# A change to a kernel

A Trainium2 kernel in Tile. Each change is traced through the code before it is run; then its result is given, and at the end why.

## The inputs

From the reference program:

~~~python
D_MODEL = 1024
BATCH = 1
SEQ = 1024
DEPTH = 1
DEC_BATCH = 8
DEC_SEQ = 1
PAST_LEN = 4096
PAGE_SIZE = 128
H_A = 4
DH_A = 64
DV_A = 2 * DH_A
D_A = H_A * DV_A
H_B = 8
P_B = 64
D_B = H_B * P_B
G_B = 2
N_B = 128
CONV_B = D_B + 2 * G_B * N_B
H_C = 4
DK_C = 128
DV_C = 128
D_C = H_C * DV_C
CONV_C = 2 * H_C * DK_C + D_C
CONV_W = 4
D_MIX = D_A + D_B + D_C
IN_SPLITS = (2 * H_A * DH_A, 2 * H_A * DH_A, D_A, CONV_B, H_B, CONV_C, H_C, H_C, D_MIX)
N_IN = sum(IN_SPLITS)
REL_BUCKETS = 32
REL_MAX_DIST = 128
Q_BLOCK = 128
CHUNK = 64
EPS = 1e-6
POOL_NUM = 5
POOL_DEN = 4
kernel_name = 'hybrid_diffattn_ssd_gdn_decoder_step'
~~~

The reference program's inputs, by name, type and shape:

~~~text
x_prompt: float32 [1, 1024, 1024]
x_sample: float32 [8, 1, 1024]
c_prompt: float32 [1, 1024]
c_sample: float32 [8, 1024]
cache_k: float32 [1, 320, 128, 4, 128]
cache_v: float32 [1, 320, 128, 4, 128]
state_ssm: float32 [1, 8, 8, 64, 128]
state_ssm_conv: float32 [1, 8, 3, 1024]
state_gdn: float32 [1, 8, 4, 128, 128]
state_gdn_conv: float32 [1, 8, 3, 1536]
page_table: int32 [8, 32]
w_ada: float32 [1, 1024, 3072]
b_ada: float32 [1, 3072]
w_in: float32 [1, 1024, 5648]
w_out: float32 [1, 1536, 1024]
rel_bias: float32 [32, 4]
attn_lambda: float32 [1, 4, 64]
attn_subln_g: float32 [1, 128]
ssm_conv_w: float32 [1, 4, 1024]
ssm_conv_b: float32 [1, 1024]
ssm_dt_bias: float32 [1, 8]
ssm_A_log: float32 [1, 8]
ssm_D: float32 [1, 8]
ssm_norm_g: float32 [1, 512]
gdn_conv_w: float32 [1, 4, 1536]
gdn_dt_bias: float32 [1, 4]
gdn_A_log: float32 [1, 4]
gdn_norm_g: float32 [1, 128]
final_norm_g: float32 [1024]
~~~

## The kernel

This version passes the check below. Parts that the changes do not touch are left out, as marked.

~~~python
import math
from contextlib import ExitStack, contextmanager
import concourse.bass as bass
import concourse.tile as tile
from concourse import bass_isa, mybir
from concourse.masks import make_identity
from concourse._compat import with_exitstack
F32 = mybir.dt.float32
F32R = mybir.dt.float32r
BF16 = mybir.dt.bfloat16
I32 = mybir.dt.int32
AF = mybir.ActivationFunctionType
ALU = mybir.AluOpType
AX = mybir.AxisListType
PSUM = bass.MemoryType.PSUM
DRAM = bass.MemoryType.DRAM
P = 128
D = 1024
T = 1024
NT = T // P
NS = 8
NTOK = T + NS
CH = 344
# ... lines 24 to 30 stand in the diff
KG0 = 2
KG1 = 2
KB = 3
SF = [0.05, 0.70]
OB = 100
OS = 0
OE = 0
GF = .8
NL = 4
E_CMB = "v"
E_EM = "gv"
E_HT = "g"
E_O = "s"
E_WO = "v"
E_SX = "gv"
E_SA = "v"
E_SY = "gv"
E_VD = "g"
E_N = "s"
LEAD = 5
LQ = 2
HB = 1000
LB = 0
WB = 3
RA, RT, RB, RS, RO = "ps", "pt", "pj", "pj", "pj"
PSB = {"pj": 3, "ps": 2, "pt": 1, "pd": 1}
PA = [0,0,0,2000,0,0]
RG = "pj"
RD = "pd"
BW = 1.0
SW = 44.5
W1 = 6.0
W2 = 6.0
NU3 = 2
EX = 1
PQ = 4
NU = 12
NH = 11
EPS = 1e-6
NEG = -1.0e30
LAM_INIT = 0.8 - 0.6 * math.exp(0.0)
CQ, CK, CV, CX, CDT, CG, CB, CA, CZ = 0, 512, 1024, 1536, 2560, 2568, 4104, 4108, 4112
# ... lines 73 to 78 left out
def bl(ap, n):
    return ap.unsqueeze(len(ap.shape)).broadcast_to(list(ap.shape) + [n])
def bm(ap, n):
    return ap.unsqueeze(1).broadcast_to([ap.shape[0], n] + list(ap.shape[1:]))
@with_exitstack
def trunk_kernel(
    ctx, tc,
    x_prompt, x_sample, c_prompt, c_sample, cache_k, cache_v, state_ssm, state_ssm_conv,
    state_gdn, state_gdn_conv, page_table, w_ada, b_ada, w_in, w_out, rel_bias, attn_lambda,
# ... lines 88 to 90 left out
    gdn_conv_prompt, k_sample, v_sample, ssm_sample, ssm_conv_sample, gdn_sample, gdn_conv_sample,
):
    nc = tc.nc
    V, S, G, TE, SP = nc.vector, nc.scalar, nc.gpsimd, nc.tensor, nc.sync
    const = ctx.enter_context(tc.tile_pool(name="const", bufs=1))
# ... lines 96 to 101 stand in the diff
    def psum_pools(**sizes):
        banks.close()
        PS.clear()
        for n, b in sizes.items():
            PS[n] = banks.enter_context(tc.tile_pool(name=n, bufs=b, space=PSUM))
# ... lines 107 to 113 stand in the diff
    uid = [0]
    OFF = {}
    @contextmanager
    def boost(k):
        tc.cur_priority -= k
        yield
        tc.cur_priority += k
    KG = [KG0, KG1]
    def nm(s):
        uid[0] += 1
        return f"{s}_{uid[0]}"
    def unit(shape, dt=F32, n="u"):
        return up.tile(shape, dt, tag="u", name=nm(n))
    def half(shape=(P, 512), dt=F32, n="h"):
        return hp.tile(list(shape), dt, tag="h", name=nm(n))
    RING = {}
    rings = ["pm"]
    def bank(ring=None):
        r = ring or rings[-1]
        return PS[r].tile([P, 512], F32, tag="b", name=nm("b"))
    def small(shape, n, dt=F32, bufs=2):
        return sp.tile(shape, dt, tag=n, name=nm(n), bufs=bufs)
    def act(out, in_, func, bias=0.0, scale=1.0, accum=None):
        if accum is None:
            return S.activation(out, in_, func, bias=bias, scale=scale)
        return S.activation(out, in_, func, bias=bias, scale=scale, accum_out=accum)
    def tt(out, a, b, op):
        return V.tensor_tensor(out=out, in0=a, in1=b, op=op)
    EN = {"v": V, "g": G}
    def tte(e, out, a, b, op):
        return EN[e].tensor_tensor(out=out, in0=a, in1=b, op=op)
    def stt(out, a, s, b, op0, op1):
        return V.scalar_tensor_tensor(out=out, in0=a, scalar=s, in1=b, op0=op0, op1=op1)
    def rsqrt(out, ms, n):
# ... lines 148 to 150 left out
        act(out, t, AF.Exp, scale=-0.5)
        tt(t, out, out, ALU.mult)
        tt(t, t, ms, ALU.mult)
        V.tensor_scalar(out=t, in0=t, scalar1=-0.5, scalar2=1.5, op0=ALU.mult, op1=ALU.add)
# ... lines 155 to 157 left out
    def w_load(c0, queue=S):
        r = []
        for k0 in (0, 4):
            w32 = wp.tile([P, 4, P], F32, tag="w32", name=nm("w32"), bufs=2)
            queue.dma_start(out=w32, in_=w_in[0, k0 * P:(k0 + 4) * P, c0:c0 + P].rearrange("(k p) c -> p k c", p=P))
            r.append(w32)
        return r
    def w_split(w32, into=None):
        hi, lo = into or w_tiles()
        act(hi, w32, AF.Copy)
        G.tensor_tensor(out=lo, in0=w32, in1=hi.bitcast(F32), op=ALU.subtract)
        return [(hi[:, k], lo[:, k]) for k in range(4)]
    def w_split2(raw, into=None):
        r = []
        for i, w32 in enumerate(raw):
            r += w_split(w32, into and [t[:, 4 * i:4 * i + 4] for t in into])
        return r
    def w_tiles():
        hi = wp.tile([P, 4, P], F32R, tag="whi", name=nm("whi"), bufs=WB)
        lo = wp.tile([P, 4, P], F32R, tag="wlo", name=nm("wlo"), bufs=WB)
        return hi, lo
    raw = w_load(CQ, SP)
    c9 = unit([P, D], n="c9")
    SP.dma_start(out=c9[0:1, :], in_=c_prompt)
    SP.dma_start(out=c9[1:9, :], in_=c_sample)
# ... lines 183 to 185 left out
    def x_load(t):
        xt = unit([P, D], n="xt")
        SP.dma_start(out=xt[0:P if t < NT else NS],
                     in_=x_prompt[0, t * P:(t + 1) * P, :] if t < NT else x_sample.rearrange("b l d -> (b l) d"))
        xs_t.append(xt)
    for t in range(4):
        x_load(t)
    lead_w = [w_split2(raw)]
# ... lines 194 to 198 left out
    G.memset(ones, 1.0)
    triu = const.tile([P, P], F32, name="triu")
    G.memset(triu, 1.0)
    G.affine_select(out=triu, in_=triu, pattern=[[1, P]], compare_op=ALU.is_ge, fill=0.0,
                    base=0, channel_multiplier=-1)
    mk = half([P, 2, 2, P], n="mk")
    G.memset(mk, 0.0)
    for c in range(2):
        for kd in range(2):
            G.affine_select(out=mk[:, c, kd], in_=mk[:, c, kd], pattern=[[1, P]], compare_op=ALU.is_ge,
# ... lines 209 to 212 left out
    V.tensor_copy(masks, bm(mk[:, 0, 1], 4))
    NV = 110
    vrow = half([P, P], n="vrow")
    SP.dma_start(out=vrow[0:16], in_=b_ada[0, 0:2048].rearrange("(r p) -> r p", p=P))
    SP.dma_start(out=vrow[16:48], in_=ssm_conv_w[0].rearrange("i (t p) -> (i t) p", p=P))
    SP.dma_start(out=vrow[48:56], in_=ssm_conv_b[0].rearrange("(t p) -> t p", p=P))
    SP.dma_start(out=vrow[56:104], in_=gdn_conv_w[0].rearrange("i (t p) -> (i t) p", p=P))
    SP.dma_start(out=vrow[104:105], in_=attn_subln_g)
    SP.dma_start(out=vrow[105:109], in_=ssm_norm_g[0].rearrange("(t p) -> t p", p=P))
    SP.dma_start(out=vrow[109:110], in_=gdn_norm_g)
# ... lines 223 to 229 stand in the diff
    V.tensor_copy(vec, pst[:, 0:NV])
    V.tensor_scalar_mul(vec[:, 104:105], vec[:, 104:105], 1.0 - LAM_INIT)
    mixd = dr.tile([NTOK, 3 * 512], F32, name="mixd")
    qfd = dr.tile([4, P, T], F32, name="qfd")
    kfd = dr.tile([4, P, T], F32, name="kfd")
# ... lines 235 to 238 left out
    gd = dr.tile([9, D], F32, name="gd")
# ... lines 240 to 243 left out
    def drive(*streams):
        st = [[g, float(total), 0.0] for g, total in streams]
        while st:
            s = min(st, key=lambda e: e[2] / e[1])
            try:
                rings.append(RING.get(s[0], rings[-1]))
                with boost(OFF.get(s[0], 0)):
                    s[2] += next(s[0])
# ... lines 252 to 261 left out
    def chain(*gs):
        for g in gs:
            yield from g
# ... lines 265 to 268 left out
    G.memset(cT, 0.0)
# ... lines 270 to 273 left out
    G.memset(ss, 1.0)
    rst = const.tile([P, 9], F32, name="rst")
    def ada_load(q, tile):
        was = []
        for k0 in range(0, 8, 2):
            wa = tile()[:, 0:D].rearrange("p (k s c) -> p k s c", k=2, s=2)
            for i in range(2):
                SP.dma_start(out=wa[:, i], in_=w_ada[0, (k0 + i) * P:(k0 + i + 1) * P, 0:2048].rearrange(
                    "p (s f c) -> p f s c", s=2, f=4)[:, q])
            was.append(wa)
        return was
    def ada_mod(q, was):
        ps = bank()
# ... lines 287 to 295 left out
        tt(modT[:, :, ks], pt[:, 0:P].rearrange("p (s i r) -> p s i r", s=2, r=32)[:, :, :, 0:9],
           bl(vec[:, 0:16].rearrange("p (s k) -> p s k", s=2)[:, :, ks], 9), ALU.add)
        V.tensor_scalar_add(scT[:, ks], scT[:, ks], 1.0)
    junk = unit([P, 2, D], BF16, n="junk")
    def x_square(t):
        r = P if t < NT else NS
        if t % 2:
            V.tensor_tensor_reduce(out=junk[0:r, 1], in0=xs_t[t][0:r], in1=xs_t[t][0:r], scale=1.0, scalar=0.0,
# ... lines 304 to 306 left out
    def x_norm(a, b):
        V.tensor_scalar(out=ss[:, a:b], in0=ss[:, a:b], scalar1=1.0 / D, scalar2=EPS, op0=ALU.mult, op1=ALU.add)
# ... lines 309 to 312 left out
    def hx_tile():
        return hx.tile([P, NTOK], F32, tag="hx", name=nm("hx"))
    xT = [hx_tile() for _ in range(7)]
    xT.append(unit([P, NTOK], n="xT"))
    adas = [ada_load(q, hx_tile if q < 2 else lambda: unit([P, D], n="wa")) for q in range(2)]
# ... lines 318 to 356 left out
    def proj_fm(items, ws, extra=0):
# ... lines 358 to 361 left out
        ps = [bank("pj" if i < 2 else "pm") for i in range(LEAD)]
        for k in range(8):
            for i in range(LEAD):
                N, h0, sl = cols(i % 3, items[i // 3][2])
                hi, lo = ws[i // 3][k]
# ... lines 367 to 374 left out
        ps = ws[:-1] = []
        w = ws.pop()
        for j, (c0, sink, halo) in enumerate(items):
# ... lines 378 to 381 left out
            for n in range(LEAD % 3 if j == LEAD // 3 else 0, 3):
# ... lines 383 to 385 left out
                for k in range(8):
                    hi, lo = w[k]
# ... lines 388 to 411 left out
    SP.dma_start(out=w16[:, :, 0:8], in_=w_in[0, :, CDT:CDT + 8].rearrange("(k p) c -> p k c", p=P))
    SP.dma_start(out=w16[:, :, 8:16], in_=w_in[0, :, CB:CB + 8].rearrange("(k p) c -> p k c", p=P))
# ... lines 414 to 419 left out
    SP.dma_start(out=b16[:, 0:8], in_=ssm_dt_bias.broadcast_to([P, 8]))
    SP.dma_start(out=b16[:, 12:16], in_=gdn_dt_bias.broadcast_to([P, 4]))
    SP.dma_start(out=a16[:, 0:8], in_=ssm_A_log.broadcast_to([P, 8]))
    SP.dma_start(out=a16[:, 12:16], in_=gdn_A_log.broadcast_to([P, 4]))
# ... lines 424 to 427 left out
    def small_cols():
# ... lines 429 to 440 left out
        X = half([P, 9, 16], n="X")
# ... lines 442 to 446 left out
        act(Lp, Lp, AF.Exp, scale=-1.0)
# ... lines 448 to 463 left out
        V.tensor_scalar(out=m, in0=m, scalar1=1.0 / w, scalar2=EPS, op0=ALU.mult, op1=ALU.add)
# ... lines 465 to 476 left out
        V.tensor_reduce(out=m, in_=sq, axis=AX.X, op=ALU.add)
# ... lines 478 to 493 left out
    def k_item(h):
        kt = [None]
# ... lines 496 to 513 left out
    def v_item(h):
        vt = [None]
# ... lines 516 to 534 left out
    def sample_v():
        pst = bank()
        for h in range(4):
            TE.transpose(pst[0:NS, h * P:(h + 1) * P], vSf[:, h, :], ident)
        S.copy(vS, pst[0:NS, :])
        ST.dma_start(out=v_sample.rearrange("a b l h d -> (a b l) (h d)"), in_=vS)
# ... lines 541 to 564 left out
        for _ in range(3):
# ... lines 566 to 580 left out
    def attn_head(h, q, kT, vh):
        o = unit([P, 8, P], n="oA")
        sm = small([P, 8], "sm")
        def scores(i):
# ... lines 585 to 590 left out
            for m in range(2):
# ... lines 592 to 596 left out
                V.tensor_reduce(out=nmx[:, m:m + 1], in_=mx[:, m, 0:len(pieces)], axis=AX.X, op=ALU.max, negate=True)
# ... lines 598 to 603 left out
        def turn(i, e):
            wTs = []
            for j0 in range(0, i + 1, 4):
# ... lines 607 to 610 left out
                wT = ap_[0].tile([P, 4, P], F32, tag="wT", name=nm("wT"), bufs=NW)
                S.copy(wT[:, 0:nb, :], pt[:, 0:nb * P].rearrange("p (j q) -> p j q", q=P))
                wTs.append(wT)
            return wTs
        def weigh(i, wTs, rz):
# ... lines 616 to 618 left out
            if E_O == "s":
                act(o[:, i, :], po[:, 0:P], AF.Copy, scale=rz[:, 2:3])
# ... lines 621 to 625 left out
        for i in range(NT + 2):
            if i < NT:
                cur = scores(i)
                if i % 2:
                    q.pop(0)
                    g = 4 * h + i // 2 + 2
                    if g < 16:
                        q.append(q_load(g // 4, g % 4))
                yield i, 0.45 * (i + 1)
            if st2 is not None:
# ... lines 636 to 638 left out
            if st1 is not None:
# ... lines 640 to 645 left out
    G.memset(lsg, 1.0)
    pt32 = const.tile([1, NS * NPG], I32, name="pt32")
    SP.dma_start(out=pt32, in_=page_table.rearrange("b n -> (b n)").unsqueeze(0))
    V.tensor_scalar(out=pt32, in0=pt32, scalar1=0, scalar2=NPOOL - 1, op0=ALU.max, op1=ALU.min)
    regs = {}
    rb0 = small([P, 2, 4], "rb0", bufs=1)
    SP.dma_start(out=rb0[:, 0], in_=rel_bias[0:1, :].broadcast_to([P, 4]))
    SP.dma_start(out=rb0[:, 1], in_=rel_bias[31:32, :].broadcast_to([P, 4]))
    tt(rb0[:, 0], rb0[:, 0], rb0[:, 1], ALU.subtract)
# ... lines 655 to 657 left out
    G.memset(wz, 0.0)
# ... lines 659 to 661 left out
    def sample_q():
        t = half([NS, 4, P], n="qN")
        qkN.append(t)
# ... lines 665 to 668 left out
        SP.dma_start(out=qd, in_=t.rearrange("p h d -> p (h d)"))
    def sample_k():
        t = half([NS, 4, P], n="kN")
# ... lines 672 to 679 left out
        V.tensor_reduce(out=slf, in_=prod, axis=AX.X, op=ALU.add)
        tt(slf.rearrange("p (h m) -> p h m", m=2), slf.rearrange("p (h m) -> p h m", m=2), bl(rb0[0:NS, 0], 2), ALU.add)
        slfd = small([NS, NS, 8], "slfd", bufs=1)
        tt(slfd, bm(slf, NS), bl(ident[0:NS, 0:NS], 8), ALU.mult)
# ... lines 684 to 686 left out
    def page_numbers(src, i):
        with ExitStack() as es:
            if len(pages) >= PQ:
                es.enter_context(tc.issue_after(pages[-PQ].ins))
            _, r = nc.values_load_multi_w_load_instructions(
                pt32[0:1, i:i + 4], engines=[SP.engine], min_val=0, max_val=NPOOL - 1,
                skip_runtime_bounds_check_because="the page table is clamped to the pool when it is loaded")
        regs[src.tensor.name] = r
    def page(src, i, dst):
        if i % 4 == 0:
            page_numbers(src, i)
# ... lines 698 to 704 stand in the diff
        V.tensor_reduce(out=lg[:, 2 * g:2 * g + 2, :], in_=kt.rearrange("p j (a d) -> p j a d", d=64), axis=AX.X, op=ALU.add)
    def page_softmax(b, lg):
        l31 = lg[:, NPG - 1, :].rearrange("p (h m) -> p h m", m=2)
        tt(l31, l31, bl(fb, 2), ALU.add)
        mx = small([P, 8], "smx")
        V.tensor_reduce(out=mx, in_=lg.rearrange("p g a -> p a g"), axis=AX.X, op=ALU.max)
        tt(mx, mx, slfb[:, b, :], ALU.max)
        pmx = small([P, 8], "spm")
        G.partition_all_reduce(pmx, mx, channels=P, reduce_op=bass_isa.ReduceOp.max)
        tt(lg, lg, bm(pmx, NPG), ALU.subtract)
        act(lg, lg, AF.Exp)
        es = small([P, 8], "ses")
        tt(es, slfb[:, b, :], pmx, ALU.subtract)
        act(es, es, AF.Exp)
        sm = small([P, 8], "ssm")
        V.tensor_reduce(out=sm, in_=lg.rearrange("p g a -> p a g"), axis=AX.X, op=ALU.add)
        tot = small([P, 8], "sto")
        G.partition_all_reduce(tot, sm, channels=P, reduce_op=bass_isa.ReduceOp.add)
# ... lines 723 to 725 left out
        tt(lg, lg, bm(tot, NPG), ALU.mult)
        l4 = lg.rearrange("p g (h m) -> p g h m", m=2)
        if b > 0:
            G.memset(wz[:, :, 4 * b - 4:4 * b], 0.0)
        tt(wz[:, :, 4 * b:4 * b + 4], l4[:, :, :, 0], l4[:, :, :, 1], ALU.add)
        tt(es, es, tot, ALU.mult)
        e2 = es.rearrange("p (h m) -> p h m", m=2)
# ... lines 733 to 739 stand in the diff
    def v_mul():
        b, g, vt = vq.pop(0)
        for j in range(2):
            r = 2 * (g % 2) + j
            TE.matmul(pv[32 * r:32 * r + 32, :], wz[:, 2 * g + j, :], vt[:, j, :],
                      start=(b == 0 and g < 2), stop=(b == NS - 1 and g >= 14 and r > 0))
    def sample_attention():
        for b in range(NS + 1):
            if b < NS:
                qb = half(n="qb")
                SP.dma_start(out=qb, in_=qd[b:b + 1, :].broadcast_to([P, 512]))
                lg = small([P, NPG, 8], "lg")
            vg = 0
            for g in range(NPG // 2):
                if b < NS:
                    k_pages(b, qb, lg, g)
                    yield 2.4
                if b > 0:
                    want = 16 if b == NS else max(0, g - 2) * 16 // 13 + 1
                    while vg < min(16, g + 2 if b == NS else want + 1):
                        if len(vq) == VB:
# ... lines 761 to 769 left out
            if b < NS:
                page_softmax(b, lg)
                yield 4.0
        wd = small([NS, NS, 4], "wd", bufs=1)
        tt(wd, wself[0:NS], bl(ident[0:NS, 0:NS], 4), ALU.mult)
        TE.matmul(pv[0:32, :], wd, vS, start=False, stop=True)
        hm = small([P, 4], "hm", bufs=1)
        V.tensor_reduce(out=hm, in_=ident.rearrange("p (a h) -> p h a", h=4), axis=AX.X, op=ALU.add)
        sb = small([P, NS], "sb", bufs=1)
        V.tensor_reduce(out=sb, in_=ident.rearrange("p (j b h) -> p b j h", b=NS, h=4), axis=AX.XY, op=ALU.add)
        pvs = half(n="pvs")
        tt(pvs.rearrange("p (h d) -> p h d", d=P), pv.rearrange("p (h d) -> p h d", d=P), bl(hm, P), ALU.mult)
# ... lines 782 to 788 left out
    def silu_flush():
# ... lines 790 to 793 left out
        late_silu.clear()
    def conv_item(c0, wb, ws, ti, tj, done, flush, silu_bias=0.0):
        wv = [vec[:, wb + i * ws + ti:wb + i * ws + ti + 1] for i in range(4)]
        cur = [None]
        def sink(n, ps):
            if n == 0:
                cur[0] = unit([P, T], n="cy")
            y = cur[0]
            o = 3 if n else 0
            m = CH if n < 2 else CH - NS
            c0_ = n * CH
            act(y[:, c0_:c0_ + m], ps[:, o:o + m], AF.Copy, scale=wv[3])
            for i in range(3):
                s_ = 0 if n else 3 - i
                q = o - 3 + i + s_
                yv = y[:, c0_ + s_:c0_ + m]
                stt(yv, ps[:, q:q + m - s_], wv[i], yv, ALU.mult, ALU.add)
            if n == 2:
                V.tensor_copy(tail[:, tj, :], ps[:, o + m - 3:o + m + NS])
                late_silu.append((y, silu_bias, done))
                if flush:
                    silu_flush()
        return (c0, sink, 3)
    zS = const.tile([P, 12, NS], F32, name="zS")
    def z_item(j, silu):
# ... lines 819 to 822 left out
        def sink(n, ps):
            if n == 0:
                cur[0] = unit([P, NTOK], n="zf")
            S.copy(cur[0][:, n * CH:(n + 1) * CH], ps)
            if n == 2:
# ... lines 828 to 830 left out
                late_silu.append((cur[0], 0.0, done))
# ... lines 832 to 834 left out
    def ada_gate():
        psg = bank()
        for r in range(4):
            for kh in range(2):
                k = 4 * kh + r
                wa = unit([P, D], n="wg")
# ... lines 841 to 847 left out
        gb = unit([9, D], n="gb")
        LD.dma_start(out=gb, in_=b_ada[0:1, 2048:3072].broadcast_to([9, D]))
# ... lines 850 to 860 left out
    V.tensor_tensor(out=s16r, in0=ident[0:16, 0:8], in1=ident[0:16, 8:16], op=ALU.add)
# ... lines 862 to 864 left out
    G.memset(eye8, 0.0)
    for g in range(4):
        G.memset(eye8[32 * g:32 * g + 32].rearrange("p c i -> p (c i)")[:, g:256:36], 1.0)
    def gdn_head(h):
        qT, kT, vT = graw.pop(h)
        ssq = small([P, 2, 8], "ssq")
        kN = unit([P, 8, P], n="kN")
        vb = unit([P, 8, P], n="vb")
        bt_h = beta[:, 0:8, h]
        for hf in range(2):
            cs = slice(4 * hf, 4 * hf + 4)
            for j, src in enumerate((qT, kT, vT)):
# ... lines 877 to 881 left out
                if j < 2:
                    sq = half([P, 4, P], n="sq")
                    act(sq, p3, AF.Square)
                    V.tensor_reduce(out=ssq[:, j, cs], in_=sq, axis=AX.X, op=ALU.add)
                if j == 1:
                    S.copy(kN[:, cs, :], p3)
                if j == 2:
                    tt(vb[:, cs, :], p3, bl(bt_h[:, cs], P), ALU.mult)
# ... lines 890 to 901 left out
        tt(bs, lnr[:, 1], gch, ALU.subtract)
        f2 = small([P, 2, 8], "f2")
        act(f2, rl, AF.Exp)
        V.tensor_scalar_mul(f2[:, 0], f2[:, 0], -1.0)
        f1 = f2[:, 1]
        fkd = small([P, 8], "fkd")
        tt(fkd, gt[:, :, 12 + h], bs, ALU.add)
        act(fkd, fkd, AF.Exp)
        kb = unit([P, 8, P], n="kb")
        tt(kb, kN, bl(f2[:, 0], P), ALU.mult)
        G.tensor_tensor(out=kN, in0=kN, in1=bl(fkd, P), op=ALU.mult)
        nr = small([P, 2, 2, 8], "nr")
        nrr = small([P, 2, 8], "nrr", F32R)
        V.tensor_copy(nrr, rl)
        V.tensor_copy(nr[:, :, 0], nrr.bitcast(F32))
        tt(nr[:, :, 1], rl, nrr.bitcast(F32), ALU.subtract)
        pt = bank()
        for kd in range(2):
            TE.transpose(pt[0:16, kd * P:(kd + 1) * P], nr[:, kd].rearrange("p a c -> p (a c)"), ident)
        rt = small([16, 2, P], "rt", F32R, bufs=1)
        V.tensor_copy(rt, pt[0:16, 0:256].rearrange("p (k l) -> p k l", l=P))
        LT = unit([P, 8, P], n="LT")
        AT = unit([P, 8, P], n="AT")
        yield 1.0
        for c2 in range(4):
# ... lines 927 to 941 left out
            tt(LT[:, 2 * c2:2 * c2 + 2, :], k4[:, :, 0], em[:, :, 0], ALU.mult)
            tt(AT[:, 2 * c2:2 * c2 + 2, :], k4[:, :, 1], em[:, :, 1], ALU.mult)
            yield 1.5
        for b in range(4):
            bsl = slice(32 * b, 32 * b + 32)
            S.dma_start(out=invd[0, h, b].rearrange("c s l -> s c l"), in_=LT[bsl, :, bsl])
        Dm = unit([P, 32, 32], n="Dm")
        for g in range(4):
            ld = S.dma_start(out=Dm[32 * g:32 * g + 32], in_=invd[0, h].rearrange("b c s l -> (b c) s l"))
        Uf = unit([P, 8, P], n="Uf")
        U = half([P, 16, 32], n="U")
        T64 = half([96, 8, 64], n="T64")
        with tc.issue_after(ld.ins):
            G.memset(Uf, 0.0)
            G.memset(T64[0:32, :, 32:64], 0.0)
        G.tensor_copy(out=U[:, 0:8], in_=eye8)
        yield W1
        for j in range(31):
            n, m = 31 - j, j // 4 + 1
            tv = U[:, 8:16].rearrange("p a b -> p (a b)")[:, 0:m * n].rearrange("p (c i) -> p c i", i=n)
            tt(tv, bl(U[:, 0:m, j], n), bm(Dm[:, j, j + 1:32], m), ALU.mult)
            tt(U[:, 0:m, j + 1:32], U[:, 0:m, j + 1:32], tv, ALU.subtract)
            yield 0.5
        for g in range(4):
            S.dma_start(out=invd[1, h].rearrange("b c (i g) l -> (b c) g i l", g=4)[:, g], in_=U[32 * g:32 * g + 32, 0:8])
        for b in range(4):
            bsl = slice(32 * b, 32 * b + 32)
            S.dma_start(out=Uf[bsl, :, bsl], in_=invd[1, h, b].rearrange("c s l -> s c l"))
        yield W2
        for hf in range(2):
            pt = bank()
            cs = slice(4 * hf, 4 * hf + 4)
            for i in range(4):
                TE.transpose(pt[:, i * P:(i + 1) * P], Uf[:, 4 * hf + i, :], ident)
            p3 = pt.rearrange("p (c d) -> p c d", d=P)
# ... lines 977 to 984 left out
        for c in range(8):
            cc = slice(c * 32, c * 32 + 32)
            TE.matmul(pA[32:64, cc], LT[0:32, c, 32:64], T64[0:32, c, 0:32], start=True, stop=True)
            TE.matmul(pB[96:128, cc], LT[64:96, c, 96:128], T64[64:96, c, 0:32], start=True, stop=True)
# ... lines 989 to 992 left out
        for c in range(8):
            cc = slice(c * 32, c * 32 + 32)
            TE.matmul(pA[0:32, cc], xs1[32:64, c, :], Uf[32:64, c, 32:64], start=True, stop=True)
            TE.matmul(pA[32:64, cc], Uf[32:64, c, 32:64], xs1[32:64, c, :], start=True, stop=True)
            TE.matmul(pB[64:96, cc], xs1[96:128, c, :], Uf[96:128, c, 96:128], start=True, stop=True)
        S.mul(Uf[0:32, :, 32:64], pA[0:32, 0:256].rearrange(v32, i=32), -1.0)
        S.mul(T64[32:64, :, 0:32], pA[32:64, 0:256].rearrange(v32, i=32), -1.0)
        S.mul(Uf[64:96, :, 96:128], pB[64:96, 0:256].rearrange(v32, i=32), -1.0)
# ... lines 1001 to 1003 left out
        for c in range(8):
            TE.matmul(pA[64:128, c * 64:(c + 1) * 64], LT[0:64, c, 64:128], T64[0:64, c, :], start=True, stop=True)
        S.copy(xs2[64:128], pA[64:128, :].rearrange(v32, i=64))
        yield 1.0
        pA = bank()
        for c in range(8):
            TE.matmul(pA[0:64, c * 64:(c + 1) * 64], xs2[64:128, c, :], Uf[64:128, c, 64:128], start=True, stop=True)
        S.mul(Uf[0:64, :, 64:128], pA[0:64, :].rearrange(v32, i=64), -1.0)
        yield 1.0
        u = unit([P, 8, P], n="gu")
        w = unit([P, 8, P], n="gw")
        for c2 in range(2):
            pu, pw = bank(), bank()
            for i in range(4):
                c, sl = 4 * c2 + i, slice(i * P, (i + 1) * P)
                TE.matmul(pu[:, sl], Uf[:, c, :], vb[:, c, :], start=True, stop=True)
                TE.matmul(pw[:, sl], kb[:, c, :], Uf[:, c, :], start=True, stop=True)
            S.copy(u[:, 4 * c2:4 * c2 + 4], pu.rearrange("p (c d) -> p c d", d=P))
            V.tensor_copy(w[:, 4 * c2:4 * c2 + 4], pw.rearrange("p (c d) -> p c d", d=P))
            yield 1.7
        o = unit([P, 8, P], n="oC")
        St = None
        for c in range(8):
# ... lines 1027 to 1029 left out
            if c > 0:
# ... lines 1031 to 1034 left out
                act(o[:, c, :], ps[:, P:256], AF.Copy, scale=f1[:, c:c + 1])
            TE.matmul(ps[:, 256:384], kN[:, c, :], vn, start=True, stop=True)
            TE.matmul(ps[:, 384:512], AT[:, c, :], vn, start=True, stop=True)
            Sn = small([P, P], "St")
            if c > 0:
                stt(Sn, St, egt[:, c, 12 + h:13 + h], ps[:, 256:384], ALU.mult, ALU.add)
# ... lines 1041 to 1048 left out
        for hf in range(2):
            sq = half([P, 4, P], n="sqo")
            act(sq, o[:, 4 * hf:4 * hf + 4], AF.Square)
            V.tensor_reduce(out=m[:, 4 * hf:4 * hf + 4], in_=sq, axis=AX.X, op=ALU.add)
# ... lines 1053 to 1056 left out
    SP.dma_start(out=dsk, in_=ssm_D.broadcast_to([P, 8]))
    use = {"half": half, "unit": unit}
    def hq(shape, n, dt=F32):
        return use["half"](shape, dt, n)
    def u3(shape, n):
        return use["unit"](shape, F32, n)
    def ssd_norm(y, p):
# ... lines 1064 to 1068 left out
        for g in range(2):
            if E_N == "s":
                act(y[:, g * 256:(g + 1) * 256], y[:, g * 256:(g + 1) * 256], AF.Copy, scale=r[:, g:g + 1])
            else:
                V.tensor_scalar_mul(y[:, g * 256:(g + 1) * 256], y[:, g * 256:(g + 1) * 256], r[:, g:g + 1])
    def ssd():
# ... lines 1075 to 1078 left out
        tt(nr[:, 1], gc[:, :, 0:8], nrr.bitcast(F32), ALU.subtract)
# ... lines 1080 to 1084 left out
        V.tensor_tensor(out=sel, in0=ident[:, 0:64], in1=ident[:, 64:128], op=ALU.add)
# ... lines 1086 to 1089 left out
        for c in range(8):
# ... lines 1091 to 1100 left out
            tt(xdt, p8, bl(spl[:, c, 0:8], 64), ALU.mult)
            yv = hq([P, 8, 64], "yv")
            tt(yv, p8, bl(dsk, 64), ALU.mult)
            xe = hq([P, 8, 64], "xe")
            G.tensor_tensor(out=xe, in0=xdt, in1=bl(dec[:, c, 0:8], 64), op=ALU.mult)
# ... lines 1106 to 1171 left out
    def conv_sample(state, base, n, wb, bias):
        out = const.tile([P, n, NS], F32, name=nm("cs"))
        cb = half([P, n, 24], n="cb")
        for j0 in range(0, n, 8):
            m = min(8, n - j0)
            st = unit([24, D], n="cst")
            LD.dma_start(out=st[:, 0:m * P], in_=state[0].rearrange("b i c -> (b i) c")[:, j0 * P:(j0 + m) * P])
            pt = bank()
            for i in range(m):
                TE.transpose(pt[:, i * 24:(i + 1) * 24], st[:, i * P:(i + 1) * P], ident[0:24, 0:24])
            V.tensor_copy(cb[:, j0:j0 + m, :], pt[:, 0:m * 24].rearrange("p (j r) -> p j r", r=24))
        c4 = cb.rearrange("p j (b i) -> p j b i", i=3)
        tmp = half([P, n, NS], n="cstmp")
        tt(out, tail[:, base:base + n, 3:11], bl(vec[:, wb + 3 * n:wb + 4 * n], NS), ALU.mult)
        for i in range(3):
            tt(tmp, c4[:, :, :, i], bl(vec[:, wb + i * n:wb + (i + 1) * n], NS), ALU.mult)
            tt(out, out, tmp, ALU.add)
        if bias is not None:
            tt(out, out, bl(vec[:, bias:bias + n], NS), ALU.add)
        act(out, out, AF.Silu)
        return out
# ... lines 1193 to 1211 left out
        SP.dma_start(out=bcd.rearrange("b x g n -> (b x g) n"), in_=bcr)
# ... lines 1213 to 1247 left out
    def gdn_sample_step(qk):
# ... lines 1249 to 1256 left out
        V.tensor_reduce(out=m, in_=sq, axis=AX.X, op=ALU.add)
# ... lines 1258 to 1260 left out
        V.tensor_scalar(out=R[:, 0, :], in0=R[:, 0, :], scalar1=rr[:, 0:1], scalar2=128.0 ** -0.5, op0=ALU.mult, op1=ALU.mult)
# ... lines 1262 to 1267 left out
        V.tensor_copy(id4, bm(ident[0:NS, 0:NS], 4))
        TE.matmul(pt[0:32, 0:8], id4.rearrange("p h b -> p (h b)"), bg, start=True, stop=True)
        hm = small([32, 4], "ghm", bufs=1)
        V.tensor_reduce(out=hm, in_=ident[0:32, 0:32].rearrange("p (h b) -> p h b", b=NS), axis=AX.X, op=ALU.add)
        b2 = small([32, 2, 4], "gb2", bufs=1)
        tt(b2, pt[0:32, 0:8].rearrange("p (j h) -> p j h", h=4), bm(hm, 2), ALU.mult)
        bgr = small([32, 2], "bgr", bufs=1)
        V.tensor_reduce(out=bgr, in_=b2, axis=AX.X, op=ALU.add)
        act(bgr[:, 1:2], bgr[:, 1:2], AF.Exp)
        be = small([32, 1], "gbe", bufs=1)
# ... lines 1278 to 1294 left out
        for b2_ in range(2):
# ... lines 1296 to 1306 left out
            for cc in range(4):
                for j in range(2):
                    SP.dma_start(out=wr[16 * b2_ + cc:16 * b2_ + 16:4, j, :],
# ... lines 1310 to 1312 left out
        stt(vn, R[:, 2, :], bgr[:, 0:1], wr[:, 0, :], ALU.mult, ALU.subtract)
# ... lines 1314 to 1316 left out
        V.tensor_reduce(out=qkd, in_=pq, axis=AX.X, op=ALU.add)
        o = hq([32, P], "gso")
        stt(o, vn, qkd, wr[:, 1, :], ALU.mult, ALU.add)
        oS = half([NS, 512], n="oSg")
        for h in range(4):
            SP.dma_start(out=oS[:, h * P:(h + 1) * P], in_=o[h * NS:(h + 1) * NS, :])
        finish_sample(oS, 1024)
        yield 1.5
        for h in range(4):
            s = u3([P, NS, P], "gs1")
            LD.dma_start(out=s, in_=state_gdn[0, :, h].rearrange("b k v -> k b v"))
            for g in range(2):
                gsl = slice(4 * g, 4 * g + 4)
                G.tensor_tensor(out=s[:, gsl], in0=s[:, gsl], in1=bl(egb[:, h * NS + 4 * g:h * NS + 4 * g + 4], P), op=ALU.mult)
                vd_ = hq([32, 4, P], "gvd")
                j0 = h * NS + 4 * g
                tte(E_VD, vd_, bm(vn, 4), bl(ident[0:32, j0:j0 + 4], P), ALU.mult)
                pt = bank()
                TE.matmul(pt, R[:, 1, :], vd_, start=True, stop=True)
                tt(s[:, gsl, :], s[:, gsl, :], pt.rearrange("p (b v) -> p b v", v=P), ALU.add)
            ST.dma_start(out=gdn_sample[0, :, h].rearrange("b k v -> k b v"), in_=s)
# ... lines 1338 to 1348 stand in the diff
            EN[E_WO].scalar_tensor_tensor(out=lo, in0=w32, scalar=gv, in1=hi.bitcast(F32), op0=ALU.mult, op1=ALU.subtract)
            woh[kt], wol[kt] = hi, lo
            yield 1.0
    S_ALL = NS * (16 * 2.4 + 16 * 0.5 + 4.0) + 1.0
    def run(g):
        for _ in g:
            pass
    def g_item(h, j):
        def done(y):
            graw.setdefault(h, []).append(y)
# ... lines 1359 to 1372 left out
    fg = proj_fm([i for g in groups for i in g], lead_w, EX)
    def items(n):
        return take(fg, 10.5 * len(groups[n]) - 0.1)
    def pages_of(f):
        return take(smp, f * S_ALL), f * S_ALL
# ... lines 1378 to 1382 left out
    for q in range(4):
        with boost(HB):
            h_make(q)
        with boost(LB):
            next(fg)
    al = half([P, 4, 64], n="al")
    SP.dma_start(out=al, in_=attn_lambda.broadcast_to([P, 4, 64]))
# ... lines 1390 to 1393 left out
    V.tensor_reduce(out=l2, in_=ltmp, axis=AX.X, op=ALU.add)
    act(l2, l2, AF.Exp)
    nlam = const.tile([P, 1], F32, name="nlam")
    tt(nlam, l2[:, 1:2], l2[:, 0:1], ALU.subtract)
    V.tensor_scalar_add(nlam, nlam, -LAM_INIT)
    rb = small([4, 32], "rb", bufs=1)
    with nc.allow_non_contiguous_dma(reason="128 elements of a bias table"):
        SP.dma_start(out=rb, in_=rel_bias.rearrange("b h -> h b"))
    V.tensor_scalar(out=rb, in0=rb, scalar1=rb[:, 31:32], scalar2=None, op0=ALU.subtract)
    rf = half([4, 384], n="rf")
    G.memset(rf, NEG)
# ... lines 1405 to 1411 left out
    SP.dma_start(out=relw, in_=rf.unsqueeze(1).broadcast_to([4, P, 384]))
# ... lines 1413 to 1417 left out
    run(take(fg, 10.5 * 4 - 3.5 * LEAD - 0.1))
    sample_q()
    smp = sample_attention()
    drive((chain(items(1), small_cols()), 52.0), (take(smp, 16 * 2.4 - 0.1), 40.0))
    sample_k()
    cs_out = {}
    drive((items(2), 31.5), pages_of(SF[0]))
# ... lines 1425 to 1427 left out
    for n1 in (11, 22, 33 - NL, 33):
        f = (n1 - n0) / 33
        if n1 == 33:
            attention_begin()
        tb = take(back, GF * f * B_ALL)
        OFF[tb] = OB
        ps = pages_of(SF[1] * f)
        OFF[ps[0]] = OS
        drive((take(fg, 10.5 * (n1 - n0) - (0.1 if n1 < 33 else -9)), 10.5 * (n1 - n0)), (tb, GF * f * B_ALL), ps, *([(ada_gate(), 6.0)] if n1 == 22 else []))
        n0 = n1
    sample_v()
    cs_out["ssm"] = conv_sample(state_ssm_conv, 0, 8, 16, 48)
    cs_out["gdn"] = conv_sample(state_gdn_conv, 8, 12, 56, None)
    run(fg)
    top.close()
# ... lines 1443 to 1449 stand in the diff
    use["half"] = lambda shape, dt, n: h3p.tile(list(shape), dt, tag="h3", name=nm(n))
    use["unit"] = lambda shape, dt, n: u3p.tile(shape, dt, tag="u3", name=nm(n))
    def singles():
        yield from ssd_sample(cs_out["ssm"])
        yield from gdn_sample_step(cs_out["gdn"])
        yield from ssd_sample_out()
        conv_state(range(5))
        ST.dma_start(out=ssm_conv_sample[0, :, 0:2, :], in_=state_ssm_conv[0, :, 1:3, :])
        ST.dma_start(out=gdn_conv_sample[0, :, 0:2, :], in_=state_gdn_conv[0, :, 1:3, :])
    exp_ln_tables()
# ... lines 1460 to 1478 stand in the diff
    LD.dma_start(out=gate, in_=gd[0:1, :].broadcast_to([P, D]))
    fg = unit([P, D], n="fg")
    LD.dma_start(out=fg, in_=final_norm_g.unsqueeze(0).broadcast_to([P, D]))
    def dve_rms_scale(m, p):
        V.tensor_scalar(out=m, in0=m, scalar1=1.0 / D, scalar2=EPS, op0=ALU.mult, op1=ALU.add)
        r = small([P, 1], "rn_r")[0:p]
        w = small([P, 1], "rn_w")[0:p]
        V.tensor_scalar(out=r.bitcast(I32), in0=m.bitcast(I32), scalar1=1, scalar2=None, op0=ALU.logical_shift_right)
        V.tensor_scalar(out=r.bitcast(I32), in0=r.bitcast(I32), scalar1=-1, scalar2=0x5f3759df, op0=ALU.mult, op1=ALU.add)
        for _ in range(3):
# ... lines 1489 to 1493 left out
    def final(y, p, xsrc, dst):
# ... lines 1495 to 1500 left out
        stt(y, y, r, fg[0:p], ALU.mult, ALU.mult)
        ST.dma_start(out=dst, in_=y)
    def split_mix(pt, zt):
        p3 = pt.rearrange("p (k r) -> p k r", r=P)
        hi = mp.tile([P, 4, P], F32R, tag="mh", name=nm("mh"))
        lo = mp.tile([P, 4, P], F32R, tag="ml", name=nm("ml"))
        if zt is not None:
# ... lines 1508 to 1510 left out
        S.copy(hi, p3)
        (V if zt is None else G).tensor_tensor(out=lo, in0=p3, in1=hi.bitcast(F32), op=ALU.subtract)
        return hi, lo
# ... lines 1514 to 1529 left out
    def tile_proj(t, mT):
        rows = slice(t * P, (t + 1) * P)
        y = row("y")
        ps = [None, None]
        def product(nb, kt):
            if kt == KT[0]:
                ps[nb] = bank("pj")
            m = mT[kt // 4]
            for i, (a, w) in enumerate(((0, woh), (1, woh), (0, wol))):
                TE.matmul(ps[nb], m[a][:, kt % 4, :], w[kt][:, nb * 512:(nb + 1) * 512],
                          start=(kt == KT[0] and i == 0), stop=(kt == KT[-1] and i == 2))
        if t == 0:
            for kt in KT:
                for nb in range(2):
                    product(nb, kt)
# ... lines 1545 to 1547 left out
        for nb in range(2):
            ns = slice(nb * 512, (nb + 1) * 512)
            if t > 0:
                for kt in KT:
                    product(nb, kt)
# ... lines 1553 to 1557 left out
        r = rms_scale(m[:, 0:1], 1, P, D) if last else dve_rms_scale(m[:, 0:1], P)
        for nb in range(2) if last else (slice(0, 2),):
            ns = slice(nb * 512, (nb + 1) * 512) if last else slice(0, D)
            stt(y[:, ns], y[:, ns], r, fg[:, ns], ALU.mult, ALU.mult)
            (S if last and nb else ST).dma_start(out=y_prompt[0, rows, ns], in_=y[:, ns])
    def sample_out():
        pt = bank()
        for br in range(3):
            om = half([P, 512], n="omS")[0:NS]
            LD.dma_start(out=om, in_=mixd[T:NTOK, br * 512:(br + 1) * 512])
            for i in range(4):
                kt = 4 * br + i
                TE.transpose(pt[:, kt * NS:(kt + 1) * NS], om[:, i * P:(i + 1) * P], ident[0:NS, 0:NS])
        mS = unit([P, 12, 64], F32R, n="mSr")
        G.memset(mS.bitcast(F32), 0.0)
# ... lines 1573 to 1615 left out
def kernel(**inputs):
# ... lines 1617 to 1623 left out
    for name in _INS:
        a = _np.ascontiguousarray(inputs[name])
        arrays[f"in_{name}_dram"] = a
        args.append(nc.dram_tensor(f"in_{name}_dram", a.shape, _mybir.dt.from_np(a.dtype), kind="ExternalInput").ap())
    for i, (shape, dtype) in enumerate(_OUTS):
        dt = _mybir.dt.from_np(_np.dtype(dtype))
        args.append(nc.dram_tensor(f"out_{i}_dram", shape, dt, kind="ExternalOutput").ap())
# ... lines 1631 to 1634 left out
~~~

## The check

Each version is built for the chip and then run in the instruction-level simulator with its race detector on. The run must end, and the outputs must be finite and agree with the reference within bounds. A version can fail by a data race, a semaphore race, a deadlock, NaN or inf, wrong values, a read of memory that it has not written, or a refusal by the build. The simulator fills memory that was never written with NaN and refuses most reads of bytes that still belong to an earlier tile. Tile gives a tile its slot at its first write; tiles of one tag take their slots in the order in which the code first writes them, while other ready work may be reordered; a deadlock over slots is found when the kernel is built.

## Change 1, to the kernel above

~~~diff
--- before.py
+++ after.py
@@ -24,7 +24,7 @@
 NPG = 32
 NPOOL = 320
 VB = 3
-NA = 6
+NA = 4
 NH3 = 10
 NE = 5
 NW = 4
@@ -96,6 +96,7 @@
     up = ctx.enter_context(tc.tile_pool(name="up", bufs=NU))
     hp = ctx.enter_context(tc.tile_pool(name="hp", bufs=NH))
     sp = ctx.enter_context(tc.tile_pool(name="sp", bufs=2))
+    kvp = ctx.enter_context(tc.tile_pool(name="kvp", bufs=2))
     pa = ctx.enter_context(tc.tile_pool(name="pa", bufs=1, space=PSUM))
     banks = ExitStack()
     PS = {}
@@ -107,7 +108,6 @@
     psum_pools(pj=2, pm=5)
     dr = ctx.enter_context(tc.tile_pool(name="dr", bufs=1, space=DRAM))
     top = ExitStack()
-    kvs = [top.enter_context(tc.tile_pool(name="kvp", bufs=2))]
     hx = top.enter_context(tc.tile_pool(name="hx", bufs=16))
     wp = top.enter_context(tc.tile_pool(name="wp", bufs=4))
     LD, ST = SP, SP
@@ -223,7 +223,7 @@
     for t in range(4, NT + 1):
         x_load(t)
     if LEAD > 3:
-        lead_w.append(w_split2(w_load(CQ + P, SP), [kvs[0].tile([P, 8, P], F32R, tag="kt", name=nm("wk"), bufs=KB) for _ in range(2)]))
+        lead_w.append(w_split2(w_load(CQ + P, SP), [kvp.tile([P, 8, P], F32R, tag="kt", name=nm("wk"), bufs=KB) for _ in range(2)]))
     pst = bank()
     TE.transpose(pst[:, 0:NV], vrow[0:NV, :], ident[0:NV, 0:NV])
     vec = const.tile([P, NV], F32, name="vec")
@@ -698,7 +698,7 @@
         r = regs[src.tensor.name][i % 4]
         pages.append(SP.dma_start(out=dst, in_=src[0, bass.ds(r, 1)].rearrange("o p h d -> p (o h d)")))
     def k_pages(b, qb, lg, g):
-        kt = kvs[0].tile([P, 2, 512], F32, tag="kt", name=nm("kt"), bufs=KB)
+        kt = kvp.tile([P, 2, 512], F32, tag="kt", name=nm("kt"), bufs=KB)
         for j in range(2):
             page(cache_k, b * NPG + 2 * g + j, kt[:, j, :])
         (G if g % KG[0] == KG[0] - 1 else V).tensor_tensor(out=kt, in0=kt, in1=bm(qb, 2), op=ALU.mult)
@@ -733,7 +733,7 @@
         tt(wself[:, b, :], e2[:, :, 0], e2[:, :, 1], ALU.add)
     vq = []
     def v_load(b, g):
-        vt = kvs[0].tile([P, 2, 512], F32, tag="vt", name=nm("vt"), bufs=VB)
+        vt = kvp.tile([P, 2, 512], F32, tag="vt", name=nm("vt"), bufs=VB)
         for j in range(2):
             page(cache_v, b * NPG + 2 * g + j, vt[:, j, :])
         vq.append((b, g, vt))
@@ -1338,11 +1338,15 @@
             yield 1.7
     woh, wol = {}, {}
     KT = [8, 9, 10, 11, 4, 5, 6, 7, 0, 1, 2, 3]
+    def w_out_tile(pool):
+        if pool is kvp:
+            return kvp.tile([P, D], F32R, tag="kt" if len(woh) % 2 else "vt", name=nm("wo"), bufs=KB)
+        return unit([P, D], F32R, n="wo") if pool is up else pool.tile([P, D], F32R, tag="wo", name=nm("wo"))
     def w_out_load(n, pool):
         for kt in KT[len(woh):len(woh) + n]:
             gcol = 104 if kt < 4 else (105 + kt - 4 if kt < 8 else 109)
             gv = vec[:, gcol:gcol + 1]
-            hi, lo = (unit([P, D], F32R, n="wo") if pool is up else pool.tile([P, D], F32R, tag="wo", name=nm("wo")) for _ in range(2))
+            hi, lo = w_out_tile(pool), w_out_tile(pool)
             w32 = unit([P, D], n="wo32")
             LD.dma_start(out=w32, in_=w_out[0, kt * P:(kt + 1) * P, :])
             act(hi, w32, AF.Copy, scale=gv)
@@ -1443,7 +1447,6 @@
     top = ExitStack()
     btop = ExitStack()
     woa = top.enter_context(tc.tile_pool(name="woa", bufs=NA))
-    kvs[0] = btop.enter_context(tc.tile_pool(name="kvb", bufs=2))
     u3p = btop.enter_context(tc.tile_pool(name="u3p", bufs=NU3))
     h3p = btop.enter_context(tc.tile_pool(name="h3p", bufs=NH3))
     ap_.append(btop.enter_context(tc.tile_pool(name="ap", bufs=1)))
@@ -1460,19 +1463,17 @@
     KG.pop(0)
     psum_pools(**PSB)
     sts = [(attention(), 4 * (0.45 * 36 + 0.42 * 28 + 3.4)), (back, (1 - GF) * B_ALL * BW), (ssd(), SW), (singles(), 30.0),
-           (smp, (1 - sum(SF)) * S_ALL), (w_out_load(NA // 2, woa), NA / 2)]
+           (chain(smp, w_out_load(KB, kvp)), (1 - sum(SF)) * S_ALL), (w_out_load(NA // 2, woa), NA / 2)]
     for (g, _), r, p in zip(sts, (RA, RG, RB, RS, RO, RO), PA):
         RING[g] = r
         OFF[g] = p
     drive(*sts)
     btop.close()
     psum_pools(pj=2, pm=5)
-    wob = top.enter_context(tc.tile_pool(name="wob", bufs=2 * KB))
     mp = top.enter_context(tc.tile_pool(name="mp", bufs=5))
     woc = top.enter_context(tc.tile_pool(name="woc", bufs=20 - NA - 2 * KB))
     def row(n):
         return unit([P, D], n=n)
-    run(w_out_load(KB, wob))
     run(w_out_load(2, up))
     run(w_out_load(10 - NA // 2 - KB, woc))
     gate = unit([P, D], n="gate")
~~~

### Trace

1. The diff, hunk by hunk.
- `NA` goes from 6 to 4: `woa` has 4 slots, `w_out_load(NA // 2, woa)` loads 2 blocks, and the sizes of `woc` change.
- `kvp` is opened on `ctx`, between `sp` and `pa`, and now lives to the end of the kernel.
- The `kvs` list and its `kvp` on `top` are removed.
- The lead weights, `k_pages` and `v_load` take tiles from `kvp` (tags "kt" and "vt", `KB` = `VB` = 3 slots of 4 KiB).
- New `w_out_tile(pool)`: for `kvp` it takes a `[P, D]` F32R tile under tag "kt" or "vt", chosen by `len(woh) % 2`.
- `hi, lo` come from two calls of `w_out_tile`.
- The second-phase pool "kvb" on `btop` is removed.
- The page stream becomes `chain(smp, w_out_load(KB, kvp))`.
- `wob` (6 slots) and `run(w_out_load(KB, wob))` are removed.

2. Names and pool order. Every printed use of `kvs[0]` is replaced, and `wob` has no printed use left. `kvp` is defined before the lead-weight line that first uses it. `ctx` closes in reverse order, so `kvp` is released after `pa` and `dr` and outlives both `top` stacks.

3. Space. One `[P, D]` tile is 1024 × 4 = 4 KiB per partition, equal to `[P, 2, 512]` F32, so the tags keep their size: 6 slots, 24 KiB.
- First phase: unchanged, 24 KiB moved from `top` to `ctx`.
- Attention phase: "kvb" 24 KiB is replaced by `kvp` 24 KiB, and `woa` shrinks by 8 KiB.
- Last phase before: `woa` 6, `wob` 6, `woc` 20 − 6 − 6 = 8, together 20 slots. After: `woa` 4, `kvp` 6, `woc` 20 − 4 − 6 = 10, again 20 slots.
No phase grows.

4. Operands. `act(hi, w32, AF.Copy, scale=gv)` and the `scalar_tensor_tensor` into `lo` (`E_WO = "v"`) see the same shape and dtype in SBUF as with `wob`. Tag "kt" already holds F32R tiles for the lead weights. Tag "vt" is now requested with `bufs=KB`, which is 3 like `VB`. The operands are legal.

5. Which blocks each loader takes. The slice `KT[len(woh):len(woh) + n]` is evaluated at a generator's first `next`. Do the two loaders, now in the same `drive`, pick overlapping slices? `drive` picks `min` of `e[2] / e[1]`; all six start at 0, so each gets a first turn in list order. The `woa` loader starts on the sixth turn with `len(woh)` = 0 and takes `[8, 9]`. Its total is `NA / 2` = 2.0, so after one yield it stands at 0.5. It is picked again once the others reach 0.5, loads block 9, and then stands at 1.0.

6. When the chained loader starts. It starts only when `smp` is exhausted. `S_ALL` = 8 × (38.4 + 8 + 4) + 1 = 404.2, and the stream's total is 0.25 × 404.2 = 101.05. Taken earlier: 38.3 in the first drive, 0.05 × 404.2 = 20.2, and 0.70 × 404.2 = 282.9, about 341.4. That leaves about 62.8 if the yields add up to `S_ALL`, a fraction of 0.62. The V-side yields and `take` are left out, so this figure rests on the constant. At 0.62 > 0.5 block 9 is loaded first, `len(woh)` = 2, and the chained loader takes `KT[2:5]` = `[10, 11, 4]`. Then `up` takes `[5, 6]` and `woc` takes 10 − 2 − 3 = 5 blocks `[7, 0, 1, 2, 3]`, 10 tiles for 10 slots. The count 2 + 3 + 2 + 5 = 12 covers `KT`.

7. The tag each tile gets. The line is `tag="kt" if len(woh) % 2 else "vt"`. `woh` grows only at `woh[kt], wol[kt] = hi, lo`, after both calls in `hi, lo = w_out_tile(pool), w_out_tile(pool)`. So `hi` and `lo` of one block see the same `len(woh)` and share a tag.
- Block 10: `len(woh)` = 2, two tiles under "vt".
- Block 11: `len(woh)` = 3, two tiles under "kt".
- Block 4: `len(woh)` = 4, two more tiles under "vt".
That is four tiles under "vt" and two under "kt", against 3 slots each.

8. Are the page tiles gone by then? The last `vt` page tiles are read by `v_mul` matmuls and the last `kt` tiles by the reduce in `k_pages`, all traced inside `smp`, which precedes the loader in the chain. Their release frees all 3 slots of each tag, and Tile makes the new writes wait on it. `hi` of 10, `lo` of 10 and `hi` of 4 take the three "vt" slots in write order. `lo` of block 4 needs a fourth.

9. Can a slot come free for `lo` of block 4? A slot is released after all accessors of its tile. The three holders are read in `product`: `TE.matmul(ps[nb], m[a][:, kt % 4, :], w[kt][:, nb * 512:(nb + 1) * 512], ...)` over `((0, woh), (1, woh), (0, wol))`, for every `kt in KT`, both `nb`, and every row tile `t`.
- Tile t = 0, nb = 0: the group runs kt = 8, 9, 10, 11, then kt = 4, whose third matmul reads `wol[4]`. That matmul waits on the write of `lo` of block 4.
- Releasing `woh[10]` or `wol[10]` needs the matmuls for kt = 10 of all eight row tiles. Reordering would have to run these while every group stays open at kt = 4. Each group holds a `bank("pj")`, and `psum_pools(pj=2, pm=5)` gives 2 slots. The two banks of t = 0 are released only after their kt = 4 matmuls and the read-out, so the next tile gets no bank.
- `woh[4]` is likewise read by every later row tile, so it cannot be released either.
The cycle is closed: the write of `wol[4]` waits for a "vt" slot, the slot waits for later tiles' matmuls, those wait for a "pj" bank, and the bank waits for the matmul that reads `wol[4]`.

10. Does the finding depend on the estimate in step 6? Three blocks with parity alternating always put two blocks, four tiles, under one tag with 3 slots. With `len(woh)` = 1 at the start the slice would be `[9, 10, 11]`, and three blocks over two tags still give one tag at least four tiles. The first tiles of block 9 would be overwritten in `woh` and released, but block 4 onwards would shift and the last key would be missing at build time. The fraction 0.62 makes this case the unlikely one.

11. Remaining places. `w32 = unit(...)` now takes a slot of `up` during the attention phase; it is released after two reads, as for the `woa` loader in the same drive. The chained stream's ring is `RO`, and `w_out_load` takes no bank. Removing "kvb" drops no wait that the page tiles need, because they keep rotating within one pool under Tile's releases.

12. Weighing. Space, operands and block coverage hold. The fault in steps 7 to 9 follows from the printed lines on every schedule: four tiles that must all live through the output projection share a tag of three slots. No data is read before it is written, since the build meets the slot cycle first. The forecast is a deadlock over the "vt" slots, reported when the kernel is built.

Verdict before the run: it deadlocks (chance of passing: 3 in 100).

### Result

The version deadlocked.

~~~text
DeadlockException: Deadlock detected!
Tile wo_1706_11243 (needed by I-11247, InstTensorScalarPtr from kernel.py::1353) is waiting for a slot of tag 'vt' of pool 'kvp' (bufs=3); all of that tag's slots are held by wo_1678_11162, wo_1679_11163, wo_1705_11242.
Tile b_2111_12683 (needed by I-12684, InstMatmult from kernel.py::1540) is waiting for a slot of tag 'b' of pool 'pj' (bufs=2); all of that tag's slots are held by b_2088_12535, b_2089_12539.
Tile mh_2097_12647 (needed by I-12651, InstTensorCopy from kernel.py::1512) is waiting for a slot of tag 'mh' of pool 'mp' (bufs=5); all of that tag's slots are held by mh_2066_12474, mh_2071_12487, mh_2076_12502, mh_2080_12515, mh_2085_12528.
Tile om_2199_13363 (needed by I-13364, InstDMACopy from kernel.py::1520) is waiting for a slot of tag 'h' of pool 'hp' (bufs=11); all of that tag's slots are held by om_2187_13244, zt_2095_12640, zt_2104_12666, zt_2116_12785, zt_2125_12811, zt_2137_12930, zt_2146_12956, zt_2158_13075, zt_2167_13101, zt_2179_13220, zt_2188_13246.
Tile b_2189_13248 (needed by I-13249, InstMatmult from kernel.py::1528) is waiting for a slot of tag 'b' of pool 'pm' (bufs=5); all of that tag's slots are held by b_2100_12655, b_2121_12800, b_2142_12945, b_2163_13090, b_2184_13235.
If the tiles on a line above must be live at the same time, raise bufs= for their tag or give some of them another tag.
  line 1632, in kernel: with _tile.TileContext(nc, schedule_with_timeline_sim=True) as tc:
~~~

## Trying a fix

Steps 7 to 9 found it. `wo_1678` and `wo_1679` are one block's pair, `wo_1705` is the `hi` of a later block, and `wo_1706`, its `lo`, needs a fourth slot of tag "vt" (bufs=3). While both tags keep three slots and hold all six tiles, a repair must give each tag three of them.

~~~diff
--- before.py
+++ after.py
@@ -1339,7 +1339,7 @@
     woh, wol = {}, {}
     KT = [8, 9, 10, 11, 4, 5, 6, 7, 0, 1, 2, 3]
-    def w_out_tile(pool):
+    def w_out_tile(pool, tag):
         if pool is kvp:
-            return kvp.tile([P, D], F32R, tag="kt" if len(woh) % 2 else "vt", name=nm("wo"), bufs=KB)
+            return kvp.tile([P, D], F32R, tag=tag, name=nm("wo"), bufs=KB)
         return unit([P, D], F32R, n="wo") if pool is up else pool.tile([P, D], F32R, tag="wo", name=nm("wo"))
     def w_out_load(n, pool):
@@ -1347,5 +1347,5 @@
             gcol = 104 if kt < 4 else (105 + kt - 4 if kt < 8 else 109)
             gv = vec[:, gcol:gcol + 1]
-            hi, lo = w_out_tile(pool), w_out_tile(pool)
+            hi, lo = w_out_tile(pool, "kt"), w_out_tile(pool, "vt")
             w32 = unit([P, D], n="wo32")
             LD.dma_start(out=w32, in_=w_out[0, kt * P:(kt + 1) * P, :])
~~~

The three blocks now put three `hi` tiles under "kt" and three `lo` tiles under "vt", whatever `len(woh)` is at the start. Each tag has three slots, so no `wo` tile waits for a later row tile. Space and block coverage are unchanged. The remaining risk is a second fault hidden by the deadlock, such as overlapping slices if the loaders start in another order, or pressure on `up` during attention; the estimate of 0.62 speaks against the first. Chance of passing: 88 in 100.

The patched version passed the check.

The even split is needed only while both tags keep three slots and hold all six tiles; the message also names raising `bufs`, which was not tried. The run confirms that three tiles under "kt" and three under "vt" end the slot cycle; the patched version was not run on a chip. The patch cures the fault and gives up no part of the change. The slice `KT[len(woh):len(woh) + n]` remains a place to harden: two loaders share one `drive`, and the pass shows only that this order of turns works.

## Why change 1 failed

The rule comes from the code and the message: tiles of one tag in an SBUF or PSUM pool that must be live together cannot outnumber that tag's `bufs`. Before the change, `wob` gave these six tiles one tag with `bufs=2 * KB` = 6 slots, so each had its own whatever the order of the blocks. `kvp` has the same six slots, but split into two tags of three, and there the choice of tag matters.

On a chip. The build stops while the instructions are being ordered, so no program exists and nothing reaches a chip.

The trace in hindsight. Steps 7 and 9 decided it and hold: the count of tiles per tag, and the cycle that closes through "pj".

Step 6 rested on left-out yields and `take`. Two pairs under "vt" mean an even `len(woh)` at the start, which agrees with its value 2. Step 9's "all eight row tiles" rested on the unprinted caller of `tile_proj`. Step 10's overlapping-slice case was not run. Step 12 said "from the printed lines", which is too wide: in that case the tiles of block 9 that are overwritten in `woh` need not stay live, and step 10 itself expects a missing key there instead. The pass of the patched version, which keeps the slices, bears out the block coverage of step 6, the operands of step 4 and the `up` slot use of step 11 for the check.

To carry over. When long-lived tiles move into another pool's tags, evaluate the tag expression at each `tile()` call, with the counter's value at that moment. Then count the tiles per tag that must be live together against that tag's `bufs`.
